# A change to a kernel

A Trainium2 kernel in Tile. Each change is traced through the code before it is run; then its result is given, and at the end why.

## The inputs

From the reference program:

~~~python
D_MODEL = 2048
BATCH = 1
SEQ = 128
DEPTH = 1
DEC_BATCH = 1
DEC_SEQ = 256
PAST_LEN = 128
GRID_W = 64
HEAD_DIM = 128
W_A = D_MODEL // 4
W_B = D_MODEL // 4
W_C = D_MODEL // 4
W_D = D_MODEL // 4
N_HEADS_A = W_A // HEAD_DIM
N_HEADS_B = W_B // HEAD_DIM
N_GROUPS_D = 4
GROUP_D = W_D // N_GROUPS_D
POOL_WINDOWS = (2, 4, 8, 16)
CHUNK_A = 64
CHUNK_B = 128
CONV_W = 3
D_FF = 5632
EPS = 1e-6
SPLIT_SIZES = (W_A,) * 5 + (W_B,) * 2 + (W_C,) * 3 + (W_D,)
D_IN = sum(SPLIT_SIZES)
SPLIT_POINTS = [int(v) for v in np.cumsum(SPLIT_SIZES)[:-1]]
kernel_name = 'hymba_style_diffusion_hgrn2_sgu_conv_pool_step'
_first_inputs = setup_inputs
_narrow_inputs = setup_inputs
~~~

The reference program's inputs, by name, type and shape:

~~~text
x_prompt: float32 [1, 128, 2048]
x_sample: float32 [1, 256, 2048]
c: float32 [1, 2048]
state_hgrn: float32 [1, 1, 2, 4, 128, 128]
c_ctx: float32 [2048]
w_ada: float32 [1, 2048, 12288]
b_ada: float32 [1, 12288]
norm_mix: float32 [1, 2048]
norm_ffn: float32 [1, 2048]
w_in: float32 [1, 2048, 5632]
lb_logits: float32 [1, 2, 512]
hgrn_norm: float32 [1, 512]
sgu_norm: float32 [1, 512]
w_sgu: float32 [1, 4, 128, 128]
b_sgu: float32 [1, 4, 128]
w_conv_c: float32 [1, 3, 512]
w_pool: float32 [1, 4, 128, 128]
pool_scale: float32 [1, 512]
w_out: float32 [1, 2048, 2048]
w_up: float32 [1, 2048, 11264]
w_conv_ffn: float32 [1, 3, 11264]
w_down: float32 [1, 5632, 2048]
norm_final: float32 [2048]
~~~

## The kernel

This version passes the check below.

~~~python
import numpy as np
import concourse.bass as bass
import concourse.tile as tile
from concourse import mybir
from concourse._compat import with_exitstack
F32 = mybir.dt.float32
F32R = mybir.dt.float32r
U8 = mybir.dt.uint8
AF = mybir.ActivationFunctionType
ALU = mybir.AluOpType
PSUM = bass.MemoryType.PSUM
P = 128
D = 2048
KD = D // P
T = 384
TP = 128
TS = 256
NG = 3
D_FF = 5632
GRID_W = 64
EPS = 1e-6
RANGES = ((0, TP, 0), (TP, T, 1))
WINDOWS = (2, 4, 8, 16)
LEVELS = (1, 2, 4, 8, 16, 32, 64)
PAD = 8
PW = PAD + TP + 2 * PAD + TS + PAD
OFF = (PAD, PAD + TP + 2 * PAD)
W_V, W_GBV, W_U, W_DX, W_CC, W_CH, W_CB, W_H0 = range(8)
N_WIN = 11
ROUNDS = ((0, 2), (2, 6), (6, 16))
ADA_PE = ((3, (0, 1)), (2, (1,)), (4, (0, 1)))
ADA_DVE = ((2, (0, 1)), (5, (0, 1, 2, 3)))
PARTS = ((0, 16), (16, 14), (30, 14))
SMALLS = (
    ("c", 32), ("norm_mix", 16), ("norm_ffn", 16), ("norm_final", 16), ("b_ada", 96),
    ("hgrn_norm", 4), ("sgu_norm", 4), ("pool_scale", 4), ("lb", 8),
    ("wcc", 12), ("wcf", 264),
)
T_DMA = 1.46
T_MM = 0.165
T_MM512 = 0.218
class Engine:
    def __init__(self, eng, pipe, key, fixed, slow, fast, quick):
        self._e, self._p, self._k = eng, pipe, key
        self._f, self._s, self._q, self._quick = fixed, slow, fast, quick
    def __getattr__(self, name):
        f = getattr(self._e, name)
        if name == "dma_start":
            return f
        rate = self._q if name in self._quick else self._s
        def call(*args, **kw):
            out = kw["out"] if "out" in kw else args[0]
            n = 1
            for d in out.shape[1:]:
                n *= d
            self._p.book(self._k, self._f + rate * n)
            return f(*args, **kw)
        return call
class Pipe:
    def __init__(self, nc, pools, look_dma, look_split, backlog):
        self.nc = nc
        self.V = Engine(nc.vector, self, "d", 0.075, 1.04e-3, 0.52e-3, ("tensor_copy", "tensor_scalar"))
        self.S = Engine(nc.scalar, self, "a", 0.14, 0.83e-3, 0.83e-3, ())
        self.pools = pools
        self.LD, self.LS = look_dma, look_split
        self.backlog = backlog
        self.chunks = []
        self.threads = []
        self.now = 0.0
        self.clock = {"d": 0.0, "a": 0.0, "q": 0.0}
        self.end = 0.0
    def add(self, **chunk):
        self.chunks.append(chunk)
    def book(self, key, cost):
        self.clock[key] = max(self.clock[key], self.now) + cost
        self.end = max(self.end, self.clock[key])
    def dma(self, c):
        raw = self.pools["raw"].tile([P, 1024], F32, tag="raw", name="raw")
        self.nc.sync.dma_start(raw, c["src"])
        c["raw"] = raw
        self.clock["q"] = max(self.clock["q"], self.now) + T_DMA
        c["there"] = self.clock["q"] + 2.0
    def split(self, c):
        if not c.get("split", True):
            return 0
        def gen():
            c["hi"] = self.pools["hi"].tile([P, 1024], F32R, tag="hi", name="whi")
            c["lo"] = self.pools["lo"].tile([P, 1024], F32R, tag="lo", name="wlo")
            self.S.copy(c["hi"], c["raw"])
            yield
            self.V.tensor_sub(c["lo"], c["raw"], c["hi"].bitcast(F32))
        c["gen"] = gen()
        self.threads.insert(sum(t[0] in self.splits for t in self.threads), [c["gen"], c["there"]])
        self.splits.append(c["gen"])
        return 1
    splits = []
    def spawn(self, gen, delay=0.0):
        self.threads.append([gen, self.clock[delay] + 0.1 if isinstance(delay, str) else self.now + delay])
    def start(self, gen):
        self.spawn(gen)
        self.step(self.threads[-1])
    def step(self, th):
        self.end = self.now
        try:
            wait = next(th[0])
        except StopIteration:
            self.threads.remove(th)
            if th[0] in self.splits:
                self.splits.remove(th[0])
            return False
        th[1] = self.clock[wait] + 0.1 if isinstance(wait, str) else max(self.end, self.now) + (wait or 0.1)
        return True
    def run_threads(self):
        for th in list(self.threads):
            own = th[0] in self.splits
            while th in self.threads and th[1] <= self.now and (own or max(self.clock["d"], self.clock["a"]) - self.now < self.backlog):
                self.step(th)
    def finish(self, gen=None):
        while True:
            left = [th for th in self.threads if gen is None or th[0] is gen]
            if not left:
                return
            for th in left:
                while self.step(th):
                    pass
    def run(self):
        n = len(self.chunks)
        nxt, ahead = 0, 0
        for i in range(-self.LD, n):
            if 0 <= i + self.LD < n:
                self.dma(self.chunks[i + self.LD])
            if i < -1:
                continue
            while nxt < min(n, max(i + 1, min(i + self.LD, n))) and ahead < self.LS + (i >= 0):
                ahead += self.split(self.chunks[nxt])
                nxt += 1
            if i < 0:
                continue
            c = self.chunks[i]
            ahead -= c.get("split", True)
            if c.get("pre"):
                c["pre"]()
            if self.now < c["there"]:
                self.now = c["there"]
                self.run_threads()
            if c.get("gen"):
                self.finish(c["gen"])
            for cost in c["mm"](c):
                self.now += cost
                self.run_threads()
            self.chunks[i] = None
@with_exitstack
def trunk(ctx, tc, a, o):
    nc = tc.nc
    const = ctx.enter_context(tc.tile_pool(name="const", bufs=1))
    wp = ctx.enter_context(tc.tile_pool(name="wp", bufs=1))
    sp = ctx.enter_context(tc.tile_pool(name="sp", bufs=20))
    hp = ctx.enter_context(tc.tile_pool(name="hp", bufs=1))
    tmp = ctx.enter_context(tc.tile_pool(name="tmp", bufs=2))
    psa = ctx.enter_context(tc.tile_pool(name="psa", bufs=5, space=PSUM))
    psm = ctx.enter_context(tc.tile_pool(name="psm", bufs=3, space=PSUM))
    class WPool:
        def __init__(self, bufs):
            self.bufs = bufs
        def tile(self, *args, **kw):
            return wp.tile(*args, bufs=self.bufs, **kw)
    pipe = Pipe(nc, {"raw": WPool(5), "hi": WPool(3), "lo": WPool(3)}, 5, 2, 2.5)
    V, S, G, PE, SY = pipe.V, pipe.S, nc.gpsimd, nc.tensor, nc.sync
    def slot(name, dtype=F32, shape=(P, 4, T)):
        return sp.tile(list(shape), dtype, tag="s", name=name)
    def row_tile(name):
        return tmp.tile([P, T], F32, name=name, tag="t", bufs=3)
    def wide(name):
        return hp.tile([P, 512], F32, name=name, tag="v2", bufs=4)
    def pair(name):
        return hp.tile([P, 2, T], F32, name=name, tag="kq", bufs=6)
    def acc(name):
        return psa.tile([P, 512], F32, tag="acc", name=name)
    def misc(name):
        return psm.tile([P, 512], F32, tag="m", name=name)
    def pe(cost, out, *args, **kw):
        PE.matmul(out, *args, **kw)
        pipe.now += cost
    n_small = sum(n for _, n in SMALLS)
    x = [slot(f"x{i}") for i in range(4)]
    sm = const.tile([P, n_small], F32, name="sm")
    posr = const.tile([P, 32], F32, name="posr")
    pos = wide("pos")
    misc_c = const.tile([P, 2 * P], F32, name="misc_c")
    def load_x(i, t, q):
        q.dma_start(t, a["xT"][i * 512:(i + 1) * 512].rearrange("(k p) t -> p k t", p=P))
    load_x(0, x[0], SY)
    SY.dma_start(posr, a["pos_r"].rearrange("p k c -> p (k c)"))
    SY.dma_start(sm, a["smalls"])
    S.dma_start(misc_c, a["misc"])
    load_x(1, x[1], SY)
    S.dma_start(pos, a["pos_c"].rearrange("p k c -> p (k c)"))
    load_x(2, x[2], SY)
    load_x(3, x[3], SY)
    ident = misc_c[:, 0:P]
    ones = misc_c[:, P:2 * P]
    one1 = misc_c[:, P:P + 1]
    at, off = {}, 0
    for name, n in SMALLS:
        at[name] = sm[:, off:off + n]
        off += n
    cvec = at["c"].rearrange("p (k v) -> p k v", v=2)
    b_ada = at["b_ada"].rearrange("p (i k) -> p i k", k=KD)
    wcc = at["wcc"].rearrange("p (m w) -> p m w", w=3)
    wcf = at["wcf"].rearrange("p (m w) -> p m w", w=3)
    eps = const.tile([P, 1], F32, name="eps")
    G.memset(eps, EPS)
    mhalf = const.tile([P, 4], F32, name="mhalf")
    G.memset(mhalf, -0.5)
    masks = const.tile([P, 8, P], U8, name="masks")
    mix = {}
    sqacc = const.tile([P, T], F32, name="sqacc")
    mods = const.tile([P, 6, KD, 2], F32, name="mods")
    def late_constants():
        for i in range(2):
            m = wide("mload")
            G.dma_start(m, a["masks"][:, 512 * i:512 * (i + 1)])
            V.tensor_copy(masks[:, 4 * i:4 * i + 4].rearrange("p l t -> p (l t)"), m)
    def mixer_weights():
        t = slot("mixw", shape=(P, 12, P))
        mix["wsT"], mix["wpl"], mix["bsg"] = t[:, 0:4], t[:, 4:8], t[:, 8:12]
        G.dma_start(mix["wsT"], a["w_sguT"].rearrange("h s p -> s h p"))
        G.dma_start(mix["wpl"], a["w_pool"].rearrange("g i o -> i g o"))
        G.dma_start(mix["bsg"], a["b_sgu"].rearrange("(o n) -> o n", o=1).to_broadcast([P, 512]).rearrange("q (h p) -> q h p", h=4))
    def mixer_state():
        mix["st0"] = slot("st0", shape=(P, 8, P))
        G.dma_start(mix["st0"], a["state"].rearrange("d h k v -> k (d h) v"))
    lb8 = at["lb"]
    lbt = const.tile([P, 4, 8], F32, name="lbt")
    V.tensor_max(lbt[:, 0], lb8, lb8)
    V.tensor_sub(lbt[:, 1], lb8, lbt[:, 0])
    S.activation(lbt[:, 2], lbt[:, 1], AF.Exp)
    V.reciprocal(lbt[:, 3], lbt[:, 2])
    V.tensor_mul(lbt[:, 2], lbt[:, 2], lbt[:, 3])
    lb = lbt[:, 0]
    V.tensor_sub(lb, lbt[:, 2], lbt[:, 2])
    omlb = lbt[:, 1]
    V.tensor_scalar(out=omlb, in0=lb, scalar1=-1.0, scalar2=1.0, op0=ALU.mult, op1=ALU.add)
    pick = const.tile([P, 64], F32, name="pick")
    G.memset(pick, 0.0)
    G.memset(pick[:, 31:32], 1.0)
    svp = const.tile([P, 64], F32, name="svp")
    V.memset(svp, 0.0)
    sv = svp[:, 0:2 * KD].rearrange("p (k v) -> p k v", v=2)
    S.activation(sv, cvec, AF.Silu)
    def mean_square_rows(ps, sq):
        for g in range(NG):
            pe(0.21, ps[:, g:g + 1], sq[:, g * P:(g + 1) * P], one1, start=True, stop=True)
    def rstd_of(ps, n, count, name):
        r = tmp.tile([P, n], F32, name=f"{name}_r")
        V.tensor_scalar(out=r, in0=ps[:, 0:n], scalar1=1.0 / count, scalar2=EPS, op0=ALU.mult, op1=ALU.add)
        q = tmp.tile([P, n], F32, name=f"{name}_q")
        G.tensor_tensor(out=q, in0=r, in1=mhalf[:, 0:n], op=ALU.pow)
        return q
    def diags(q):
        out = []
        for g in range(NG):
            dg = tmp.tile([P, P], F32, name="dg", bufs=3)
            V.tensor_scalar(out=dg, in0=ident, scalar1=q[:, g:g + 1], scalar2=None, op0=ALU.mult)
            out.append(dg)
        return out
    def broadcast_rows(dst, dgs):
        for g in range(NG):
            pe(0.22, dst[:, g * P:(g + 1) * P], ones, dgs[g], start=True, stop=True)
    bc1 = tmp.tile([P, T], F32, name="bc1", bufs=1)
    def add_pos(xt, i, pos, posr):
        lat = xt[:, :, TP:T].rearrange("p k (r c) -> p k r c", c=GRID_W)
        if i < 2:
            add = posr[:, 16 * i:16 * i + 16].rearrange("p (k c) -> p k c", c=4).unsqueeze(3).to_broadcast([P, 4, 4, GRID_W])
        else:
            add = pos[:, 256 * (i - 2):256 * (i - 1)].rearrange("p (k c) -> p k c", c=GRID_W).unsqueeze(2).to_broadcast([P, 4, 4, GRID_W])
        for k in range(4):
            V.tensor_add(lat[:, k], lat[:, k], add[:, k])
    n1 = {}
    def input_squares(i):
        add_pos(x[i], i, pos, posr)
        n1[i] = slot("sq0")
        S.activation(n1[i], x[i], AF.Square)
    def input_sums(i):
        if i == 0:
            n1["ps"] = misc("ps_n1")
        for k in range(4):
            PE.matmul(n1["ps"][:, 0:T], ones, n1[i][:, k], start=i == 0 and k == 0, stop=i == 3 and k == 3)
    def input_norm():
        v1 = row_tile("v1")
        S.activation(v1, n1["ps"][:, 0:T], AF.Sqrt, bias=eps, scale=1.0 / D)
        V.reciprocal(bc1, v1)
    def columns(ps, n, place):
        tr = tmp.tile([P, 8, 32], F32, name="tr")
        V.transpose(tr[:, 0:n].rearrange("p j c -> p (j c)"), ps[:, 0:32 * n])
        j0 = 0
        for i, k0, m in place:
            dst = mods[:, i, k0:k0 + m]
            V.tensor_add(dst, tr[:, j0:j0 + m, 0:2], b_ada[:, i, k0:k0 + m].unsqueeze(2).to_broadcast([P, m, 2]))
            if i in (1, 4):
                nm = at["norm_mix" if i == 1 else "norm_ffn"][:, k0:k0 + m]
                V.scalar_tensor_tensor(out=dst, in0=dst, scalar=1.0, in1=nm.unsqueeze(2).to_broadcast([P, m, 2]), op0=ALU.add, op1=ALU.mult)
            j0 += m
    ada_ps = {}
    def ada_pe(src, key, k0, nk, place, then=None):
        w = 256 // nk
        def mm(c):
            if k0 == 0:
                ada_ps[key] = misc("ps_ada")
            ps = ada_ps[key]
            raw = c["raw"].rearrange("p (k s n) -> p k s n", k=nk, s=4)
            for k in range(k0, k0 + nk):
                for s in range(4):
                    PE.matmul(ps[32 * s:32 * s + 32, 0:w], svp[:, 2 * k:2 * k + 32], raw[:, k - k0, s], start=k == 0, stop=k == KD - 1, tile_position=(0, 32 * s))
                yield 0.07 + w * 0.00167
            if k0 + nk == KD:
                def later():
                    columns(ada_ps.pop(key), w // 32, place)
                    yield
                    if then:
                        yield from then()
                pipe.spawn(later(), 0.2)
        return dict(src=src, mm=mm, split=False)
    def ada_mod_pe(i, halves=(0, 1)):
        return [ada_pe(a["w_ada_pe"][i - 2, h, k], (i, h), k, 1, [(i, 8 * h, 8)]) for h in halves for k in range(KD)]
    ada_acc = {}
    def ada_dve(i, q4, k2):
        def mm(c):
            raw = c["raw"].rearrange("p (k n) -> p k n", k=2)
            if k2 == 0:
                ada_acc[i, q4] = [wide("aacc0"), wide("aacc1")]
            t = ada_acc[i, q4]
            for kk in range(2):
                k = 2 * k2 + kk
                for v in range(2):
                    if k == 0:
                        V.tensor_scalar(out=t[v], in0=raw[:, kk], scalar1=sv[:, k, v:v + 1], scalar2=None, op0=ALU.mult)
                    else:
                        V.scalar_tensor_tensor(out=t[v], in0=raw[:, kk], scalar=sv[:, k, v:v + 1], in1=t[v], op0=ALU.mult, op1=ALU.add)
            if k2 == 7:
                def later():
                    ps = misc("ps_mod")
                    for v in range(2):
                        for s in range(4):
                            PE.matmul(ps[32 * s:32 * s + 32, 0:P], pick[:, 31 - v:63 - v], t[v][:, s * P:(s + 1) * P], start=v == 0, stop=v == 1, tile_position=(0, 32 * s))
                    pipe.now += 0.56
                    yield 0.4
                    columns(ps, 4, [(i, 4 * q4, 4)])
                pipe.spawn(later(), "d")
            yield 0.0
        return dict(src=a["w_ada_dve"][i - 2, q4, k2], mm=mm, split=False)
    def ada_mod_dve(i, q4s):
        return [ada_dve(i, q4, k2) for q4 in q4s for k2 in range(8)]
    def mm_a(out, wh, wl, xh, xl, first, last):
        PE.matmul(out, wh, xh, start=first, stop=False)
        PE.matmul(out, wh, xl, start=False, stop=False)
        PE.matmul(out, wl, xh, start=False, stop=last)
    def mm_b(out, xh, xl, wh, wl, first, last):
        PE.matmul(out, xh, wh, start=first, stop=False)
        PE.matmul(out, xh, wl, start=False, stop=False)
        PE.matmul(out, xl, wh, start=False, stop=last)
    def split_affine(src, hi, lo, A, B, bc):
        t = row_tile("ht")
        V.tensor_mul(t, src, bc)
        yield
        for t0, t1, v in RANGES:
            S.activation(t[:, t0:t1], t[:, t0:t1], AF.Identity, scale=A[:, v:v + 1], bias=B[:, v:v + 1])
        S.copy(hi, t)
        yield
        V.tensor_sub(lo, t, hi.bitcast(F32))
    def split_into(hi, lo, src):
        S.copy(hi, src)
        V.tensor_sub(lo, src, hi.bitcast(F32))
    hh, hl = [None] * 4, [None] * 4
    def h_slots(i, name):
        hh[i] = slot(f"{name}h{i}", F32R)
        hl[i] = slot(f"{name}l{i}", F32R)
    h_done = set()
    def h_make(j):
        if j % 4 == 0:
            h_slots(j // 4, "h")
        yield from split_affine(x[j // 4][:, j % 4], hh[j // 4][:, j % 4], hl[j // 4][:, j % 4], mods[:, 1, j], mods[:, 0, j], bc1)
        h_done.add(j)
    z = {}
    yh, yl = [None] * 4, [None] * 4
    ya = []
    def y_slots(i):
        yh[i] = slot(f"yh{i}", F32R)
        yl[i] = slot(f"yl{i}", F32R)
    def need_h(n):
        while not all(k in h_done for k in range(n)):
            for th in list(pipe.threads):
                pipe.step(th)
    def win_group(grp, rnd, evac):
        k_lo, k_hi = ROUNDS[rnd]
        token_major = grp in (W_V, W_GBV)
        n_acc, width = (NG, 512) if token_major else (4, T)
        accs = []
        out = []
        for k0 in range(k_lo, k_hi, 2):
            def pre(k0=k0):
                if rnd < 2 or grp == 0:
                    need_h(k0 + 2)
                if rnd == 2 and k0 == k_lo:
                    if grp == 0:
                        mixer_weights()
                    if grp == W_CC:
                        late_constants()
                    if grp == W_CB:
                        mixer_state()
            def mm(c, k0=k0):
                if k0 == k_lo:
                    accs.extend(acc(f"acc{m}") for m in range(n_acc))
                    if rnd == 0:
                        z[grp] = slot(f"z{grp}", shape=(P, n_acc, width))
                hi = c["hi"].rearrange("p (k n) -> p k n", k=2)
                lo = c["lo"].rearrange("p (k n) -> p k n", k=2)
                for m in range(n_acc):
                    w = slice(m * P, (m + 1) * P)
                    for kk in range(2):
                        k = k0 + kk
                        xh, xl = hh[k // 4][:, k % 4], hl[k // 4][:, k % 4]
                        if token_major:
                            mm_b(accs[m], xh[:, w], xl[:, w], hi[:, kk], lo[:, kk], k == k_lo, k == k_hi - 1)
                            yield 3 * T_MM512
                        else:
                            mm_a(accs[m][:, 0:T], hi[:, kk, w], lo[:, kk, w], xh, xl, k == k_lo, k == k_hi - 1)
                            yield 3 * T_MM
                    if k0 == k_hi - 2:
                        evac(z[grp], m, accs[m][:, 0:width])
            out.append(dict(src=a["w_in"][grp, k0 // 2], mm=mm, pre=pre))
        return out
    def ev_first(zt, m, t):
        S.copy(zt[:, m], t)
    def ev_add(zt, m, t):
        V.tensor_add(zt[:, m], t, zt[:, m])
    def ev_gbv(zt, m, t):
        ev_add(zt, m, t)
        S.activation(zt[:, m], zt[:, m], AF.Gelu_apprx_tanh)
        if m == NG - 1:
            ms = tmp.tile([P, 4], F32, name="ms")
            for g in range(NG):
                S.activation(wide("junk"), zt[:, g], AF.Square, accum_out=ms[:, g:g + 1])
            q = rstd_of(ms, NG, 512, "sg")
            for g in range(NG):
                S.activation(zt[:, g], zt[:, g], AF.Copy, scale=q[:, g:g + 1])
    def ev_u(zt, m, t):
        ev_add(zt, m, t)
        S.activation(zt[:, m], zt[:, m], AF.Gelu_apprx_tanh)
        if m == 3:
            pipe.spawn(sgu(zt), "a")
    def sgu(u):
        gb = z.pop(W_GBV)
        for h in range(4):
            ps = misc("ps_sgu")
            for g in range(NG):
                pe(0.22, ps[:, g * P:(g + 1) * P], gb[:, g, h * P:(h + 1) * P], mix["wsT"][:, h], start=True, stop=True)
            yield
            t = row_tile("sgt").rearrange("p (g t) -> p g t", g=NG)
            V.scalar_tensor_tensor(out=t, in0=ps[:, 0:T].rearrange("p (g t) -> p g t", g=NG), scalar=at["sgu_norm"][:, h:h + 1],
                                   in1=mix["bsg"][:, h].unsqueeze(1).to_broadcast([P, NG, P]), op0=ALU.mult, op1=ALU.add)
            V.tensor_mul(u[:, h], t.rearrange("p g t -> p (g t)"), u[:, h])
            yield
    def ev_dx(zt, m, t):
        ev_add(zt, m, t)
        if m == 3:
            pipe.spawn(pool(z.pop(W_DX)), "d")
    def pool(d):
        inv = slot("inv")
        G.dma_start(inv.rearrange("p m t -> p (m t)"), a["invcnt"].rearrange("(o n) -> o n", o=1).to_broadcast([P, 4 * T]))
        yield 3.0
        y_slots(3)
        for m in range(4):
            w = WINDOWS[m]
            pad = wide("padx")
            G.memset(pad[:, 0:PW], 0.0)
            for (t0, t1, v) in RANGES:
                S.copy(pad[:, OFF[v]:OFF[v] + t1 - t0], d[:, m, t0:t1])
            yield
            cur, nxt, step = pad, wide("pads"), 1
            while step < w:
                n = PW - 2 * step + 1
                V.tensor_add(nxt[:, 0:n], cur[:, 0:n], cur[:, step:step + n])
                cur, nxt, step = nxt, cur, 2 * step
                yield
            for (t0, t1, v) in RANGES:
                s0 = OFF[v] - w // 2
                V.tensor_mul(nxt[:, t0:t1], cur[:, s0:s0 + t1 - t0], inv[:, m, t0:t1])
            V.tensor_sub(d[:, m], nxt[:, 0:T], d[:, m])
            yield
            ps = misc("ps_pool")
            pe(0.65, ps[:, 0:T], mix["wpl"][:, m], d[:, m], start=True, stop=True)
            sc = at["pool_scale"][:, m:m + 1]
            S.activation(yh[3][:, m], ps[:, 0:T], AF.Identity, scale=sc)
            yield
            V.scalar_tensor_tensor(out=yl[3][:, m], in0=ps[:, 0:T], scalar=sc, in1=yh[3][:, m].bitcast(F32), op0=ALU.mult, op1=ALU.subtract)
            yield
    def conv3(dst, src, w, m):
        for (t0, t1, v) in RANGES:
            V.scalar_tensor_tensor(out=dst[:, t0 + 1:t1], in0=src[:, t0:t1 - 1], scalar=w[:, m, 0:1], in1=dst[:, t0 + 1:t1], op0=ALU.mult, op1=ALU.add)
            V.scalar_tensor_tensor(out=dst[:, t0:t1 - 1], in0=src[:, t0 + 1:t1], scalar=w[:, m, 2:3], in1=dst[:, t0:t1 - 1], op0=ALU.mult, op1=ALU.add)
    def ev_ch(zt, m, t):
        ev_add(zt, m, t)
        V.tensor_mul(z[W_CC][:, m], z[W_CC][:, m], zt[:, m])
        S.activation(zt[:, m], z[W_CC][:, m], AF.Copy, scale=wcc[:, m, 1:2])
        if m == 3:
            pipe.spawn(conv(z[W_CC], zt), "a")
    def conv(cc, yc):
        for m in range(4):
            conv3(yc[:, m], cc[:, m], wcc, m)
            yield
        z.pop(W_CC)
    def ev_cb(zt, m, t):
        ev_add(zt, m, t)
        if m == 3:
            def mul():
                yc = z[W_CH]
                for m in range(4):
                    V.tensor_mul(yc[:, m], yc[:, m], zt[:, m])
                    yield
                z.pop(W_CB)
            pipe.spawn(mul(), "d")
    def ev_head(zt, m, t, hd):
        ev_add(zt, m, t)
        if m in (1, 2):
            c = 4 * (m - 1) + hd
            S.activation(zt[:, m], zt[:, m], AF.Sigmoid)
            S.activation(zt[:, m], zt[:, m], AF.Identity, scale=omlb[:, c:c + 1], bias=lb[:, c:c + 1])
        if m == 3:
            S.activation(zt[:, m], zt[:, m], AF.Silu)
            pipe.spawn(hgrn(zt, hd), "a")
    so = o["state"]
    def hgrn(zt, hd):
        z.pop(W_H0 + hd)
        vt, st0 = z[W_V], mix["st0"]
        Q, F, B = zt[:, 0], zt[:, 1], zt[:, 2]
        wk = slot("hw")
        Vf, Vb, Uf, Ub = wk[:, 0], wk[:, 1], wk[:, 2], wk[:, 3]
        kq = pair("kq")
        KM, QM = kq[:, 0], kq[:, 1]
        S.activation(Vf, F, AF.Copy, scale=-1.0, bias=1.0)
        S.activation(Vb, B, AF.Copy, scale=-1.0, bias=1.0)
        V.tensor_mul(Uf, Q, F)
        V.tensor_mul(Ub, Q, B)
        yield
        V.tensor_add(KM, Vf, Vb)
        yield
        sc = Q.rearrange("p (g t) -> p g t", g=NG)
        def products(km, qm):
            ps = misc("ps_sc")
            for g in range(NG):
                s = slice(g * P, (g + 1) * P)
                pe(0.22, ps[:, s], km[:, s], qm[:, s], start=True, stop=True)
            return ps
        def merge(ps, lev):
            V.copy_predicated(sc, masks[:, lev].unsqueeze(1).to_broadcast([P, NG, P]), ps[:, 0:T].rearrange("p (g t) -> p g t", g=NG))
        def halves(ap, b):
            v = ap.rearrange("p (n two b) -> p n two b", two=2, b=b)
            return v[:, :, 0], v[:, :, 1]
        ps = products(KM, Q)
        yield
        merge(ps, 7)
        yield
        for lev, b in enumerate(LEVELS):
            n = T // (2 * b)
            (vf0, _), (_, vb1) = halves(Vf, b), halves(Vb, b)
            (_, uf1), (ub0, _) = halves(Uf, b), halves(Ub, b)
            (k0, k1), (q0, q1) = halves(KM, b), halves(QM, b)
            S.copy(k0, vf0)
            S.copy(k1, vb1)
            S.copy(q0, ub0)
            S.copy(q1, uf1)
            yield
            ps = products(KM, QM)
            (tf0, tf1), (tb0, tb1) = [[t[:, :, 0:1] for t in halves(y, b)] for y in (F, B)]
            V.tensor_mul(uf1, uf1, tf0.to_broadcast([P, n, b]))
            V.tensor_mul(vf0, vf0, tf1.to_broadcast([P, n, b]))
            V.tensor_mul(ub0, ub0, tb1.to_broadcast([P, n, b]))
            V.tensor_mul(vb1, vb1, tb0.to_broadcast([P, n, b]))
            V.tensor_mul(tf0, tf0, tf1)
            V.tensor_mul(tb0, tb0, tb1)
            yield
            merge(ps, lev)
            yield
        pt = misc("ps_vt")
        for i, (vv, g) in enumerate(((Vf, 0), (Vb, 0), (Vf, 1), (Vb, 2))):
            PE.transpose(pt[:, i * P:(i + 1) * P], vv[:, g * P:(g + 1) * P], ident)
        pipe.now += 0.8
        vT = wide("vT")
        S.copy(vT, pt)
        yield
        pS = misc("ps_st")
        for i, g in enumerate((0, 0, 1, 2)):
            pe(0.22, pS[:, i * P:(i + 1) * P], vT[:, i * P:(i + 1) * P], vt[:, g, hd * P:(hd + 1) * P], start=True, stop=True)
        sn = wide("sn")
        S.copy(sn[:, 0:2 * P], pS[:, 0:2 * P])
        G.dma_start(so[0:2, hd].rearrange("d k v -> k d v"), sn[:, 0:2 * P].rearrange("p (d v) -> p d v", d=2))
        yield
        for d, (tt, g) in enumerate(((F, 1), (B, 2))):
            V.scalar_tensor_tensor(out=sn[:, (2 + d) * P:(3 + d) * P], in0=st0[:, 4 * d + hd], scalar=tt[:, g * P:g * P + 1],
                                   in1=pS[:, (2 + d) * P:(3 + d) * P], op0=ALU.mult, op1=ALU.add)
        yield
        po = misc("ps_o")
        for g in range(NG):
            s = slice(g * P, (g + 1) * P)
            parts = [(vt[:, g, hd * P:(hd + 1) * P], sc[:, g])]
            if g == 1:
                parts += [(st0[:, hd], Uf[:, s]), (sn[:, 3 * P:4 * P], Ub[:, s])]
            if g == 2:
                parts += [(sn[:, 2 * P:3 * P], Uf[:, s]), (st0[:, 4 + hd], Ub[:, s])]
            for i, (l, r) in enumerate(parts):
                pe(0.22, po[:, s], l, r, start=i == 0, stop=i == len(parts) - 1)
        osb, o2 = KM, QM
        S.activation(o2, po[:, 0:T], AF.Square)
        S.copy(osb, po[:, 0:T])
        yield
        pm = misc("ps_ms")
        mean_square_rows(pm, o2)
        yield
        qn = rstd_of(pm, NG, P, "hg")
        yield 0.8
        dgs = diags(qn)
        yield
        pb = misc("ps_bc")
        broadcast_rows(pb, dgs)
        if not ya:
            ya.append(slot("ya"))
        V.tensor_mul(osb, osb, zt[:, 3])
        yield
        V.scalar_tensor_tensor(out=ya[0][:, hd], in0=osb, scalar=at["hgrn_norm"][:, hd:hd + 1], in1=pb[:, 0:T], op0=ALU.mult, op1=ALU.mult)
        yield
    def merge_streams(main, side, rate):
        due, side = 0.0, list(side)
        for c in main:
            pipe.add(**c)
            due += rate
            while due >= 1.0 and side:
                pipe.add(**side.pop(0))
                due -= 1.0
        return side
    def rounds(rnd, evac):
        return [c for g in range(N_WIN) for c in win_group(g, rnd, evac)]
    def ada_start(j2):
        def then():
            for t in h_make(2 * j2), h_make(2 * j2 + 1):
                yield from t
        return [ada_pe(a["w_ada_1"][j2, k2], (0, j2), 2 * k2, 2, [(0, 2 * j2, 2), (1, 2 * j2, 2)], then) for k2 in range(8)]
    for rnd, (k0, k1) in enumerate(ROUNDS):
        ada = [c for j2 in range(k0 // 2, k1 // 2) for c in ada_start(j2)]
        if rnd == 0:
            side = ada
        else:
            main = rounds(rnd - 1, ev_first if rnd == 1 else ev_add)
            side = merge_streams(main, ada, len(ada) / (len(main) - 1.0))
        for c in side:
            pipe.add(**c)
    evs = {W_V: ev_add, W_GBV: ev_gbv, W_U: ev_u, W_DX: ev_dx, W_CC: ev_add, W_CH: ev_ch, W_CB: ev_cb}
    last = []
    for g in range(N_WIN):
        last += win_group(g, 2, evs.get(g) or (lambda zt, m, t, hd=g - W_H0: ev_head(zt, m, t, hd)))
    side_dve = [c for i, q4s in ADA_DVE if i == 2 for c in ada_mod_dve(i, q4s)]
    side_pe = [c for i, hs in ADA_PE for c in ada_mod_pe(i, hs)]
    mixed = []
    while side_dve or side_pe:
        if side_dve:
            mixed.append(side_dve.pop(0))
        for _ in range(2):
            if side_pe:
                mixed.append(side_pe.pop(0))
    side2 = merge_streams(last, mixed, 1.2)
    x2 = [None] * 4
    def load_pos():
        P2["pos"] = wide("pos2")
        G.dma_start(P2["pos"], a["pos_c"].rearrange("p k c -> p (k c)"))
    P2 = {}
    def x_pos(i):
        add_pos(x2[i], i, P2["pos"], posr)
        yield
    def residual(t, m, gi):
        if gi == 2:
            pipe.finish(P2[m // 4])
        for t0, t1, v in RANGES:
            V.scalar_tensor_tensor(out=x2[m // 4][:, m % 4, t0:t1], in0=t[:, t0:t1], scalar=mods[:, gi, m, v:v + 1],
                                   in1=x2[m // 4][:, m % 4, t0:t1], op0=ALU.mult, op1=ALU.add)
    def squares(m):
        xt = x2[m // 4][:, m % 4]
        if m == 0:
            S.activation(sqacc, xt, AF.Square)
        else:
            sq = row_tile("sq")
            S.activation(sq, xt, AF.Square)
            V.tensor_add(sqacc, sqacc, sq)
    def split_y(i, src):
        y_slots(i)
        for m in range(4):
            split_into(yh[i][:, m], yl[i][:, m], src[:, m])
    def wout_group(q4, ks, first, last):
        accs = []
        out = []
        for n, k0 in enumerate(ks):
            def pre(n=n):
                if first and q4 == 0:
                    if n == 0:
                        split_y(2, z.pop(W_CH))
                        load_pos()
                        for i in range(4):
                            x2[i] = slot(f"xr{i}")
                            load_x(i, x2[i], G)
                            P2[i] = x_pos(i)
                            pipe.spawn(P2[i], 8.0 + 3.0 * i)
                    if n == 2:
                        split_y(1, z.pop(W_U))
                if last and q4 == 0 and n == 0:
                    pipe.finish()
                    split_y(0, ya.pop())
                    z.pop(W_V)
            def mm(c, n=n, k0=k0):
                if n == 0:
                    accs.extend(acc(f"acc{m}") for m in range(4))
                hi = c["hi"].rearrange("p (k n) -> p k n", k=2)
                lo = c["lo"].rearrange("p (k n) -> p k n", k=2)
                for m in range(4):
                    w = slice(m * P, (m + 1) * P)
                    for kk in range(2):
                        k = k0 + kk
                        mm_a(accs[m][:, 0:T], hi[:, kk, w], lo[:, kk, w], yh[k // 4][:, k % 4], yl[k // 4][:, k % 4],
                             n == 0 and kk == 0, n == len(ks) - 1 and kk == 1)
                        yield 3 * T_MM
                    if n == len(ks) - 1:
                        residual(accs[m], 4 * q4 + m, 2)
                        if last:
                            squares(4 * q4 + m)
            out.append(dict(src=a["w_out"][q4, k0 // 2], mm=mm, pre=pre))
        return out
    main = [c for q4 in range(4) for c in wout_group(q4, (12, 14, 8, 10, 4, 6), True, False)]
    side2 = merge_streams(main, side2, len(side2) / 22.0)
    for c in side2:
        pipe.add(**c)
    for q4 in range(4):
        for c in wout_group(q4, (0, 2), False, True):
            pipe.add(**c)
    gh, gl = {}, {}
    def norm_rows():
        ps = misc("ps_n2")
        mean_square_rows(ps, sqacc)
        dgs = diags(rstd_of(ps, NG, D, "n2"))
        bc = misc("ps_bc2")
        broadcast_rows(bc, dgs)
        S.copy(bc1, bc[:, 0:T])
        return bc1
    def make_h2():
        pipe.finish()
        bc = norm_rows()
        h_done.clear()
        def rest(k0):
            for k in range(k0, KD, 2):
                if hh2[k // 4] is None:
                    h_slots(k // 4, "h2")
                    hh2[k // 4] = True
                yield from split_affine(x2[k // 4][:, k % 4], hh[k // 4][:, k % 4], hl[k // 4][:, k % 4], mods[:, 4, k], mods[:, 3, k], bc)
                h_done.add(k)
        hh2 = [None] * 4
        for k0 in range(2):
            pipe.spawn(rest(k0))
    def g_slots(n):
        for i in range((n + 3) // 4):
            gh[i] = slot(f"gh{i}", F32R)
            gl[i] = slot(f"gl{i}", F32R)
    def up_group(part, i):
        b0, kb = PARTS[part][0] + 2 * i, 2 * i
        accs = []
        out = []
        for k2 in range(8):
            def pre(k2=k2):
                if k2 == 0 and i == 0:
                    if part == 0:
                        make_h2()
                    g_slots(PARTS[part][1])
                if part == 0 and i == 0:
                    need_h(min(2 * k2 + 4, KD))
            def mm(c, k2=k2):
                if k2 == 0:
                    accs.extend([acc("acc0"), None, acc("acc2"), None])
                    accs[1], accs[3] = acc("acc1"), misc("acc3")
                hi = c["hi"].rearrange("p (k n) -> p k n", k=2)
                lo = c["lo"].rearrange("p (k n) -> p k n", k=2)
                for m in (0, 2, 1, 3):
                    w = slice(m * P, (m + 1) * P)
                    for kk in range(2):
                        k = 2 * k2 + kk
                        mm_a(accs[m][:, 0:T], hi[:, kk, w], lo[:, kk, w], hh[k // 4][:, k % 4], hl[k // 4][:, k % 4], k == 0, k == KD - 1)
                        yield 3 * T_MM
                    if k2 == 7 and m >= 2:
                        pipe.start(glu(accs[m - 2][:, 0:T], accs[m][:, 0:T], b0 + m - 2, kb + m - 2))
            out.append(dict(src=a["w_up"][b0 // 2, k2], mm=mm, pre=pre))
        return out
    def glu(av, ag, blk, kb):
        p, c = pair("glu"), pair("up")
        yv, yg, cv, cg = p[:, 0], p[:, 1], c[:, 0], c[:, 1]
        S.copy(cv, av)
        S.copy(cg, ag)
        S.activation(yg, cg, AF.Copy, scale=wcf[:, 44 + blk, 1:2])
        S.activation(yv, cv, AF.Copy, scale=wcf[:, blk, 1:2])
        yield
        conv3(yg, cg, wcf, 44 + blk)
        yield
        S.activation(yg, yg, AF.Silu)
        conv3(yv, cv, wcf, blk)
        yield
        V.tensor_mul(yv, yv, yg)
        yield
        S.copy(gh[kb // 4][:, kb % 4], yv)
        yield
        V.tensor_sub(gl[kb // 4][:, kb % 4], yv, gh[kb // 4][:, kb % 4].bitcast(F32))
        yield
    def down_group(part, q4):
        b0, n = PARTS[part]
        accs = []
        out = []
        for k2 in range(n // 2):
            def pre(k2=k2):
                if q4 == 0 and k2 == n // 2 - 1:
                    pipe.finish()
            def mm(c, k2=k2):
                if k2 == 0:
                    accs.extend(acc(f"acc{m}") for m in range(4))
                hi = c["hi"].rearrange("p (k n) -> p k n", k=2)
                lo = c["lo"].rearrange("p (k n) -> p k n", k=2)
                for m in range(4):
                    w = slice(m * P, (m + 1) * P)
                    for kk in range(2):
                        k = 2 * k2 + kk
                        mm_a(accs[m][:, 0:T], hi[:, kk, w], lo[:, kk, w], gh[k // 4][:, k % 4], gl[k // 4][:, k % 4], k == 0, k == n - 1)
                        yield 3 * T_MM
                    if k2 == n // 2 - 1:
                        residual(accs[m], 4 * q4 + m, 5)
                        if part == len(PARTS) - 1:
                            squares(4 * q4 + m)
            out.append(dict(src=a["w_down"][q4, b0 // 2 + k2], mm=mm, pre=pre))
        return out
    g2 = [c for i, q4s in ADA_DVE if i == 5 for c in ada_mod_dve(i, q4s)]
    for part, (b0, n) in enumerate(PARTS):
        ups = [c for i in range(n // 2) for c in up_group(part, i)]
        if part == 0:
            for c in ups[:8]:
                pipe.add(**c)
            ups = ups[8:]
        g2 = merge_streams(ups, g2, 0.6)
        for q4 in range(4):
            for c in down_group(part, q4):
                pipe.add(**c)
    for i in range(4):
        input_squares(i)
    for i in range(3):
        input_sums(i)
    pipe.chunks[1]["pre"] = lambda: (input_sums(3), input_norm())
    pipe.run()
    pipe.finish()
    bc = norm_rows()
    for m in range(KD):
        xt = x2[m // 4][:, m % 4]
        V.scalar_tensor_tensor(out=xt, in0=xt, scalar=at["norm_final"][:, m:m + 1], in1=bc, op0=ALU.mult, op1=ALU.mult)
        if m % 2 == 1:
            SY.dma_start(o["yT"][(m - 1) * P:(m + 1) * P].rearrange("(k p) t -> p k t", p=P), x2[m // 4][:, m % 4 - 1:m % 4 + 1])
def _constants():
    f32 = np.float32
    quarter = D // 4
    freq = np.exp(-np.log(f32(10000.0)) * np.arange(quarter, dtype=f32) / f32(quarter)).astype(f32)
    r = np.arange(TS // GRID_W, dtype=f32)[None, :] * freq[:, None]
    c = np.arange(GRID_W, dtype=f32)[None, :] * freq[:, None]
    pr = np.concatenate([np.sin(r), np.cos(r)], 0).astype(f32)
    pc = np.concatenate([np.sin(c), np.cos(c)], 0).astype(f32)
    s, t = np.arange(P)[:, None], np.arange(P)[None, :]
    masks = np.zeros((P, 8, P), f32)
    for i, b in enumerate(LEVELS):
        masks[:, i] = (s // (2 * b) == t // (2 * b)) & (s // b != t // b)
    masks[:, 7] = s == t
    inv = np.zeros((4, T), f32)
    for m, w in enumerate(WINDOWS):
        for t0, t1, _ in RANGES:
            n = t1 - t0
            pos = np.arange(n)
            cnt = np.clip(pos + w // 2, 0, n) - np.clip(pos - w // 2, 0, n)
            inv[m, t0:t1] = f32(1.0) / cnt.astype(f32)
    mi = np.zeros((P, 2 * P), f32)
    mi[:, 0:P] = np.eye(P)
    mi[:, P:2 * P] = 1.0
    def tiles(v):
        return np.ascontiguousarray(v.reshape(8, P, -1).transpose(1, 0, 2))
    return {"pos_r": tiles(pr), "pos_c": tiles(pc), "masks": masks.reshape(P, 8 * P), "invcnt": inv.reshape(-1), "misc": mi}
def _chunks(w, nk, cols):
    k = w.shape[0] // P
    out = []
    for cs in cols:
        g = np.concatenate([w[:, c0:c1] for c0, c1 in cs], 1)
        out.append(g.reshape(k // nk, nk, P, -1).transpose(0, 2, 1, 3).reshape(k // nk, P, -1))
    return np.stack(out)
def _weights(i):
    def cut(n, width, base=0):
        return [[(base + c, base + c + width)] for c in range(0, n, width)]
    def strips(nk, cols, tiles):
        c = _chunks(wa, nk, cols)
        return c.reshape(*c.shape[:3], nk, tiles, 4, 32).swapaxes(4, 5).reshape(c.shape)
    wa, wi, wo, wu, wd = (np.asarray(i[n])[0] for n in ("w_ada", "w_in", "w_out", "w_up", "w_down"))
    q, v, ff, fb, g, u, gbv, cb, cc, ch, dx = (512 * n for n in range(11))
    win = [[(c, c + 512)] for c in (v, gbv, u, dx, cc, ch, cb)]
    win += [[(c + h * P, c + (h + 1) * P) for c in (q, ff, fb, g)] for h in range(4)]
    up = [[(b, b + 256), (D_FF + b, D_FF + b + 256)] for b in range(0, D_FF, 256)]
    return {
        "w_ada_1": strips(2, [[(s * D + j, s * D + j + 256) for s in range(2)] for j in range(0, D, 256)], 4),
        "w_ada_pe": np.stack([strips(1, cut(D, 1024, m * D), 8) for m in range(2, 6)]),
        "w_ada_dve": np.stack([strips(2, cut(D, 512, m * D), 4) for m in range(2, 6)]),
        "w_in": _chunks(wi, 2, win),
        "w_out": _chunks(wo, 2, cut(D, 512)),
        "w_up": _chunks(wu, 2, up),
        "w_down": _chunks(wd, 2, cut(D, 512)),
    }
def _layout(i):
    def col(v):
        v = np.asarray(v).reshape(-1)
        return v.reshape(-1, P).T
    xT = np.concatenate([np.asarray(i["x_prompt"])[0], np.asarray(i["x_sample"])[0]], 0).T
    cc = np.stack([np.asarray(i["c_ctx"]), np.asarray(i["c"])[0]], -1)
    parts = {
        "c": cc.reshape(KD, P, 2).transpose(1, 0, 2).reshape(P, 32),
        "norm_mix": col(i["norm_mix"]), "norm_ffn": col(i["norm_ffn"]), "norm_final": col(i["norm_final"]),
        "b_ada": col(i["b_ada"]), "hgrn_norm": col(i["hgrn_norm"]), "sgu_norm": col(i["sgu_norm"]),
        "pool_scale": col(i["pool_scale"]), "lb": col(i["lb_logits"]),
        "wcc": np.asarray(i["w_conv_c"])[0].reshape(3, 4, P).transpose(2, 1, 0).reshape(P, 12),
        "wcf": np.asarray(i["w_conv_ffn"])[0].reshape(3, 88, P).transpose(2, 1, 0).reshape(P, 264),
    }
    sm = np.concatenate([parts[n] for n, _ in SMALLS], 1)
    out = {
        "smalls": sm, "xT": xT,
        "state": np.asarray(i["state_hgrn"])[0, 0],
        "w_sguT": np.asarray(i["w_sgu"])[0].transpose(0, 2, 1),
        "b_sgu": np.asarray(i["b_sgu"]).reshape(-1),
        "w_pool": np.asarray(i["w_pool"])[0],
    }
    out.update(_weights(i))
    out.update(_constants())
    return {n: np.ascontiguousarray(v) for n, v in out.items()}
def kernel(**inputs):
    import concourse.bacc as bacc
    from concourse.bass_utils import run_bass_kernel_spmd
    nc = bacc.Bacc("TRN2", target_bir_lowering=False, num_devices=1)
    arrays = _layout(inputs)
    ins = {n: nc.dram_tensor(f"in_{n}", v.shape, mybir.dt.from_np(v.dtype), kind="ExternalInput").ap() for n, v in arrays.items()}
    outs = {
        "yT": nc.dram_tensor("out_yT", (D, T), F32, kind="ExternalOutput").ap(),
        "state": nc.dram_tensor("out_state", (2, 4, P, P), F32, kind="ExternalOutput").ap(),
    }
    with tile.TileContext(nc) as tc, tc.manual_schedule():
        trunk(tc, ins, outs)
    r = run_bass_kernel_spmd(nc, [{f"in_{n}": v for n, v in arrays.items()}], core_ids=[0])
    got = r.results[0]
    y = got["out_yT"].T
    st = got["out_state"]
    return (np.ascontiguousarray(y[:TP])[None], np.ascontiguousarray(y[TP:])[None], st.reshape(1, 1, 2, 4, P, P))
~~~

## The check

Each version is built for the chip and then run in the instruction-level simulator with its race detector on. The run must end, and the outputs must be finite and agree with the reference within bounds. A version can fail by a data race, a semaphore race, a deadlock, NaN or inf, wrong values, a read of memory that it has not written, or a refusal by the build. The simulator fills memory that was never written with NaN and refuses most reads of bytes that still belong to an earlier tile. Tile gives a tile its slot at its first write; tiles of one tag take their slots in the order in which the code first writes them, while other ready work may be reordered; a deadlock over slots is found when the kernel is built.

## Change 1, to the kernel above

~~~diff
--- before.py
+++ after.py
@@ -30,6 +30,7 @@
 ROUNDS = ((0, 2), (2, 6), (6, 16))
 ADA_PE = ((3, (0, 1)), (2, (1,)), (4, (0, 1)))
 ADA_DVE = ((2, (0, 1)), (5, (0, 1, 2, 3)))
+START_DVE = (3, 5, 6, 7)
 PARTS = ((0, 16), (16, 14), (30, 14))
 SMALLS = (
     ("c", 32), ("norm_mix", 16), ("norm_ffn", 16), ("norm_final", 16), ("b_ada", 96),
@@ -67,7 +68,7 @@
         self.chunks = []
         self.threads = []
         self.now = 0.0
-        self.clock = {"d": 0.0, "a": 0.0, "q": 0.0}
+        self.clock = {"d": 0.0, "a": 0.0, "q": 12.0}
         self.end = 0.0
     def add(self, **chunk):
         self.chunks.append(chunk)
@@ -75,7 +76,7 @@
         self.clock[key] = max(self.clock[key], self.now) + cost
         self.end = max(self.end, self.clock[key])
     def dma(self, c):
-        raw = self.pools["raw"].tile([P, 1024], F32, tag="raw", name="raw")
+        raw = self.pools["spare" if c.get("spare") else "raw"].tile([P, 1024], F32, tag="raw", name="raw")
         self.nc.sync.dma_start(raw, c["src"])
         c["raw"] = raw
         self.clock["q"] = max(self.clock["q"], self.now) + T_DMA
@@ -125,12 +126,12 @@
                     pass
     def run(self):
         n = len(self.chunks)
-        nxt, ahead = 0, 0
-        for i in range(-self.LD, n):
-            if 0 <= i + self.LD < n:
-                self.dma(self.chunks[i + self.LD])
-            if i < -1:
-                continue
+        nxt, ahead, loaded = 0, 0, 0
+        spare = sum(bool(c.get("spare")) for c in self.chunks)
+        for i in range(-1, n):
+            while loaded < min(n, max(i + 1, spare) + self.LD):
+                self.dma(self.chunks[loaded])
+                loaded += 1
             while nxt < min(n, max(i + 1, min(i + self.LD, n))) and ahead < self.LS + (i >= 0):
                 ahead += self.split(self.chunks[nxt])
                 nxt += 1
@@ -164,7 +165,10 @@
             self.bufs = bufs
         def tile(self, *args, **kw):
             return wp.tile(*args, bufs=self.bufs, **kw)
-    pipe = Pipe(nc, {"raw": WPool(5), "hi": WPool(3), "lo": WPool(3)}, 5, 2, 2.5)
+    class Spare:
+        def tile(self, shape, dtype, tag, name):
+            return sp.tile(shape, dtype, tag="s", name=name)
+    pipe = Pipe(nc, {"spare": Spare(), "raw": WPool(5), "hi": WPool(3), "lo": WPool(3)}, 5, 2, 2.5)
     V, S, G, PE, SY = pipe.V, pipe.S, nc.gpsimd, nc.tensor, nc.sync
     def slot(name, dtype=F32, shape=(P, 4, T)):
         return sp.tile(list(shape), dtype, tag="s", name=name)
@@ -318,18 +322,18 @@
                     columns(ada_ps.pop(key), w // 32, place)
                     yield
                     if then:
-                        yield from then()
+                        then()
                 pipe.spawn(later(), 0.2)
         return dict(src=src, mm=mm, split=False)
     def ada_mod_pe(i, halves=(0, 1)):
         return [ada_pe(a["w_ada_pe"][i - 2, h, k], (i, h), k, 1, [(i, 8 * h, 8)]) for h in halves for k in range(KD)]
     ada_acc = {}
-    def ada_dve(i, q4, k2):
+    def ada_dve(src, key, k2, place, then=None):
         def mm(c):
             raw = c["raw"].rearrange("p (k n) -> p k n", k=2)
             if k2 == 0:
-                ada_acc[i, q4] = [wide("aacc0"), wide("aacc1")]
-            t = ada_acc[i, q4]
+                ada_acc[key] = [wide("aacc0"), wide("aacc1")]
+            t = ada_acc[key]
             for kk in range(2):
                 k = 2 * k2 + kk
                 for v in range(2):
@@ -345,12 +349,15 @@
                             PE.matmul(ps[32 * s:32 * s + 32, 0:P], pick[:, 31 - v:63 - v], t[v][:, s * P:(s + 1) * P], start=v == 0, stop=v == 1, tile_position=(0, 32 * s))
                     pipe.now += 0.56
                     yield 0.4
-                    columns(ps, 4, [(i, 4 * q4, 4)])
+                    columns(ps, 4, place)
+                    yield
+                    if then:
+                        then()
                 pipe.spawn(later(), "d")
             yield 0.0
-        return dict(src=a["w_ada_dve"][i - 2, q4, k2], mm=mm, split=False)
+        return dict(src=src, mm=mm, split=False)
     def ada_mod_dve(i, q4s):
-        return [ada_dve(i, q4, k2) for q4 in q4s for k2 in range(8)]
+        return [ada_dve(a["w_ada_dve"][i - 2, q4, k2], (i, q4), k2, [(i, 4 * q4, 4)]) for q4 in q4s for k2 in range(8)]
     def mm_a(out, wh, wl, xh, xl, first, last):
         PE.matmul(out, wh, xh, start=first, stop=False)
         PE.matmul(out, wh, xl, start=False, stop=False)
@@ -642,13 +649,16 @@
         return [c for g in range(N_WIN) for c in win_group(g, rnd, evac)]
     def ada_start(j2):
         def then():
-            for t in h_make(2 * j2), h_make(2 * j2 + 1):
-                yield from t
-        return [ada_pe(a["w_ada_1"][j2, k2], (0, j2), 2 * k2, 2, [(0, 2 * j2, 2), (1, 2 * j2, 2)], then) for k2 in range(8)]
+            for j in (2 * j2, 2 * j2 + 1):
+                pipe.spawn(h_make(j))
+        place = [(0, 2 * j2, 2), (1, 2 * j2, 2)]
+        if j2 in START_DVE:
+            return [ada_dve(a["w_ada_1"][j2, k2], (0, j2), k2, place, then) for k2 in range(8)]
+        return [ada_pe(a["w_ada_1"][j2, k2], (0, j2), 2 * k2, 2, place, then) for k2 in range(8)]
     for rnd, (k0, k1) in enumerate(ROUNDS):
         ada = [c for j2 in range(k0 // 2, k1 // 2) for c in ada_start(j2)]
         if rnd == 0:
-            side = ada
+            side = [dict(c, spare=True) for c in ada]
         else:
             main = rounds(rnd - 1, ev_first if rnd == 1 else ev_add)
             side = merge_streams(main, ada, len(ada) / (len(main) - 1.0))
@@ -683,13 +693,16 @@
             V.scalar_tensor_tensor(out=x2[m // 4][:, m % 4, t0:t1], in0=t[:, t0:t1], scalar=mods[:, gi, m, v:v + 1],
                                    in1=x2[m // 4][:, m % 4, t0:t1], op0=ALU.mult, op1=ALU.add)
     def squares(m):
-        xt = x2[m // 4][:, m % 4]
-        if m == 0:
-            S.activation(sqacc, xt, AF.Square)
-        else:
+        def gen():
+            xt = x2[m // 4][:, m % 4]
+            if m == 0:
+                S.activation(sqacc, xt, AF.Square)
+                return
             sq = row_tile("sq")
             S.activation(sq, xt, AF.Square)
+            yield
             V.tensor_add(sqacc, sqacc, sq)
+        pipe.spawn(gen(), "d")
     def split_y(i, src):
         y_slots(i)
         for m in range(4):
@@ -747,17 +760,17 @@
         bc = misc("ps_bc2")
         broadcast_rows(bc, dgs)
         S.copy(bc1, bc[:, 0:T])
-        return bc1
+        return bc, bc1
     def make_h2():
         pipe.finish()
-        bc = norm_rows()
+        bc_ps, bc = norm_rows()
         h_done.clear()
         def rest(k0):
             for k in range(k0, KD, 2):
                 if hh2[k // 4] is None:
                     h_slots(k // 4, "h2")
                     hh2[k // 4] = True
-                yield from split_affine(x2[k // 4][:, k % 4], hh[k // 4][:, k % 4], hl[k // 4][:, k % 4], mods[:, 4, k], mods[:, 3, k], bc)
+                yield from split_affine(x2[k // 4][:, k % 4], hh[k // 4][:, k % 4], hl[k // 4][:, k % 4], mods[:, 4, k], mods[:, 3, k], bc_ps[:, 0:T] if k < 2 else bc)
                 h_done.add(k)
         hh2 = [None] * 4
         for k0 in range(2):
@@ -856,10 +869,10 @@
     pipe.chunks[1]["pre"] = lambda: (input_sums(3), input_norm())
     pipe.run()
     pipe.finish()
-    bc = norm_rows()
+    bc_ps, bc = norm_rows()
     for m in range(KD):
         xt = x2[m // 4][:, m % 4]
-        V.scalar_tensor_tensor(out=xt, in0=xt, scalar=at["norm_final"][:, m:m + 1], in1=bc, op0=ALU.mult, op1=ALU.mult)
+        V.scalar_tensor_tensor(out=xt, in0=xt, scalar=at["norm_final"][:, m:m + 1], in1=bc_ps[:, 0:T] if m == 0 else bc, op0=ALU.mult, op1=ALU.mult)
         if m % 2 == 1:
             SY.dma_start(o["yT"][(m - 1) * P:(m + 1) * P].rearrange("(k p) t -> p k t", p=P), x2[m // 4][:, m % 4 - 1:m % 4 + 1])
 def _constants():
~~~

### Trace

1. The hunks, in order:
 - `START_DVE = (3, 5, 6, 7)` is a new constant.
 - `clock["q"]` starts at 12.0. This is bookkeeping only, but it steers emission order.
 - `dma` may take `raw` from pool "spare", which is `sp`, tag "s", 20 slots.
 - `run` loads up to `max(i + 1, spare) + LD` chunks.
 - `Spare` is a new class.
 - `then()` becomes a plain call in `ada_pe`. `ada_dve` takes src, key, place and then; its accumulators are two `wide` tiles, tag "v2", 4 buffers.
 - `ada_start` spawns two `h_make` threads (tag "t", 3 buffers; tag "s") and sends j2 = 3, 5, 6, 7 through the DVE path.
 - Round 0 ada chunks become spare.
 - `squares` becomes a spawned thread (tag "t", `sqacc`).
 - `norm_rows` also returns its PSUM tile (tag "m", 3 banks), which is read for k < 2 and for m == 0.

2. Loading. Round 0 is j2 = 0, so there are 8 spare chunks. At i = -1 the bound is max(0, 8) + 5 = 13: chunks 0 to 7 come from "s" and 8 to 12 fill the five `raw` buffers. At i = 7 the bound is still 13. At i = 8 it is 14, so chunk 13 = i + 5 takes chunk 8's slot. From there the distance is the old one, and the sync queue alone waits for that slot. This closes.

3. Tag "s". Up front there are x 4 + squares 4 + spare 8 = 16, and h0 and l0 make 18. Spare tiles need 4096 B against a 6144 B slot, so no space is added. The spare tiles are read by chunks 0 to 7 before any `z` slot is written. Later, the worst point is x3 + 8 h + 11 z = 20, which fits once x2 has been read by `h_make(11)`.

4. PSUM operand. `V.tensor_mul(t, src, bc)` and the final `scalar_tensor_tensor` now have one PSUM input and one SBUF input. The Trainium skill's PSUM page allows VectorE one tensor input from PSUM. `broadcast_rows` writes all 384 columns first. This closes.

5. `squares`. For m = 0 the generator writes `sqacc` and returns; threads step in list order, so m = 0 precedes the adds. `make_h2` and the end both call `pipe.finish()` before `norm_rows` reads `sqacc`. This closes.

6. `h_make` ordering. `h_make(1)` needs `hh[0]`, set when `h_make(0)` first steps. Spawn order is j then j + 1, and both `run_threads` and `need_h` walk the list in order. This closes as Python.

7. DVE path data. `w_ada_1` is laid out by `strips(2, ..., 4)`: [k2][P][nk, s, tile, 32], 512 columns per k. This is the form `w_ada_dve` uses with four tiles, and `columns(ps, 4, place)` has 2 + 2 columns for (0, 2*j2) and (1, 2*j2). The values are right.

8. Question: when is `later` for j2 = 5 emitted, relative to the accumulators of j2 = 7? It is spawned with delay "d", and a non-split thread steps in `run_threads` only if `max(self.clock["d"], self.clock["a"]) - self.now < self.backlog`, with backlog 2.5.
 - Round 2 has 22 main chunks (`rounds(1, ...)`, two per window) and 40 ada chunks, at 40 / 21 = 1.9 ada per main.
 - `now` is paced by DMA: 2.9 * 1.46 = about 4.2 per main; the matmuls (about 4.0) add no more.
 - Booked DVE work per main in a DVE stretch is split subtraction 0.075 + 1024 * 1.04e-3 = 1.14; evacuation about 1.9 every second main = 0.95; ada 1.9 chunks * four 512-wide ops of about 0.6 = about 4.5. The sum is about 6.6.
 - So the lead of clock "d" over `now` grows by about 2.35 per main. Nothing feeds "d" back into `now`.

9. First trips. j2 = 3 covers about 4.2 mains and builds a lead near 10. j2 = 4 stays on PE, so DVE gets about 2.1 per 4.2 and the lead drains to near zero; `later` of 3, and that of 4, can run. Middle: j2 = 5 raises the lead to about 10; its `later` is due at that clock. j2 = 6 raises it to about 20. When `now` reaches the due time the lead is about 15, above 2.5, so the thread does not step. Last: j2 = 7 starts with a lead near 20, and `later` of 5 and of 6 have still emitted nothing.

10. Buffers then. `ada_acc[key] = [wide("aacc0"), wide("aacc1")]` with "v2" `bufs=4`: j2 = 5 holds two and j2 = 6 holds two. The first write of aacc0 for j2 = 7 needs a slot of j2 = 5, whose last readers are the `pick` matmuls inside its `later`. Those come only when `need_h(12)`, in the third chunk of window 0 of the last round, steps every thread. By then ada (2, 0) has also opened two accumulators: eight tiles over four buffers.

11. Question: can those matmuls overtake? VectorE stops at aacc0 of j2 = 7. The split subtractions `V.tensor_sub(c["lo"], ...)` of the following mains stand behind it. PE matmuls of those mains need `lo` and stand before the `pick` matmuls in PE order. The Trainium skill's TensorE page says MATMULs stay in program order and only LDWEIGHTS is pulled ahead, so hardware does not rescue a queue emitted this way. The kernel is built under `tc.manual_schedule()`, and its whole thread machinery sets order by emission. If emission order is kept per engine, V waits for PE and PE waits for V. If the builder moved the ready `pick` matmuls ahead, the cycle would open; the lines do not show it doing so.

12. Raw slots tighten it: chunks of j2 = 7 cannot be consumed, so five `raw` buffers fill and the sync queue stops too.

13. A second cycle of the same kind appears at `need_h(12)`. The `later` threads of 5, 6 and 7 step in the same passes, each spawning two `h_make` threads, so six threads emit `V.tensor_mul(t, ...)` before any emits `V.tensor_sub(lo, t, ...)`. Tag "t" has 3 buffers. The fourth multiply waits for a release that needs a subtraction later in the same VectorE order. The old code ran `yield from` in sequence within each j2.

14. Weighing. Data, shapes, PSUM operands and spare slots close. Two slot cycles, over "v2" and "t", follow from emission order on VectorE and PE. They would be met as a deadlock over slots when the kernel is built. The remaining doubt is how far the builder reorders ready work under manual scheduling. The forecast is a deadlock.

Verdict before the run: it deadlocks (chance of passing: 29 in 100).

### Result

The version deadlocked.

~~~text
DeadlockException: Deadlock detected!
Tile raw_1727 (needed by I-1728, InstDMACopy from kernel.py::80) is waiting for a slot of tag 'raw' (without tag= or offset=, a tile's tag is its name) of pool 'wp' (bufs=5); all of that tag's slots are held by raw_1641, raw_1647, raw_1681, raw_1687, raw_1693.
Tile aacc0_1729 (needed by I-1731, InstTensorScalarPtr from kernel.py::58) is waiting for a slot of tag 'v2' of pool 'hp' (bufs=4); all of that tag's slots are held by aacc0_1320, aacc0_1546, aacc1_1321, aacc1_1547.
If the tiles on a line above must be live at the same time, raise bufs= for their tag or give some of them another tag.
  line 966, in kernel: with tile.TileContext(nc) as tc, tc.manual_schedule():
~~~

## Trying a fix

Steps 8 to 12 found it: aacc0_1729 is most likely j2 = 7's, 1320/1321 and 1546/1547 those of 5 and 6, their `later` unemitted; raw_1727 is the consequence of step 12. Earlier closing is needed; step 13's "t" hazard and `squares` are bounded too.

~~~diff
--- before.py
+++ after.py
@@ -307,4 +307,8 @@
             j0 += m
     ada_ps = {}
+    started = []
+    def launch(gen, delay):
+        started.append(gen)
+        pipe.spawn(gen, delay)
     def ada_pe(src, key, k0, nk, place, then=None):
         w = 256 // nk
@@ -324,5 +328,5 @@
                     if then:
                         then()
-                pipe.spawn(later(), 0.2)
+                launch(later(), 0.2)
         return dict(src=src, mm=mm, split=False)
     def ada_mod_pe(i, halves=(0, 1)):
@@ -333,5 +337,10 @@
             raw = c["raw"].rearrange("p (k n) -> p k n", k=2)
             if k2 == 0:
+                pipe.now = max(pipe.now, pipe.clock["d"])
                 ada_acc[key] = [wide("aacc0"), wide("aacc1")]
+            if k2 == 4:
+                for gen in started:
+                    pipe.finish(gen)
+                started.clear()
             t = ada_acc[key]
             for kk in range(2):
@@ -354,5 +363,5 @@
                     if then:
                         then()
-                pipe.spawn(later(), "d")
+                launch(later(), "d")
             yield 0.0
         return dict(src=src, mm=mm, split=False)
@@ -650,6 +659,8 @@
     def ada_start(j2):
         def then():
-            for j in (2 * j2, 2 * j2 + 1):
-                pipe.spawn(h_make(j))
+            def both():
+                for j in (2 * j2, 2 * j2 + 1):
+                    yield from h_make(j)
+            launch(both(), 0.0)
         place = [(0, 2 * j2, 2), (1, 2 * j2, 2)]
         if j2 in START_DVE:
@@ -693,4 +704,5 @@
             V.scalar_tensor_tensor(out=x2[m // 4][:, m % 4, t0:t1], in0=t[:, t0:t1], scalar=mods[:, gi, m, v:v + 1],
                                    in1=x2[m // 4][:, m % 4, t0:t1], op0=ALU.mult, op1=ALU.add)
+    squaring = []
     def squares(m):
         def gen():
@@ -703,5 +715,8 @@
             yield
             V.tensor_add(sqacc, sqacc, sq)
-        pipe.spawn(gen(), "d")
+        if len(squaring) > 2:
+            pipe.finish(squaring.pop(0))
+        squaring.append(gen())
+        pipe.spawn(squaring[-1], "d")
     def split_y(i, src):
         y_slots(i)
~~~

At `k2 == 4` every earlier `later` and the `h_make` pair it starts are emitted, so the next group opens with at most one older accumulator pair: four "v2" tiles. One thread per j2 holds one "t" tile, and x2 is read before h12 is written. Clearing the VectorE lead at each opening keeps threads from starving. The risk is the shifted emission in the last round, where tags "s" and "m" are nearly full. Chance of passing: 66 in 100.

The patched version passed the check.

The pass agrees with the cause: the sweep emits the `later` of every `ada_dve` column except possibly the newest one's before the next accumulator pair opens, so at most one older pair is open then. The patched version was not run on a chip. No run tested the sweep, `pipe.clock["d"]`, `both()` or `squaring` hunks alone. The VectorE lead is cleared only at an opening and can grow again within a group, so the sweep is what guarantees the bound. The patch gives up the two separate `h_make` threads per column, and the sweep at `k2 == 4` also covers columns outside the start. Columns on `ada_pe` are swept only by a later `ada_dve` group.

## Why change 1 failed

The deciding rule comes from the code and the message: "v2" has four slots, a column takes two, and a pair is freed only after the `pick` matmuls in its `later`. So at most one older pair may be open when the next is first written.

In the first kernel all start columns used `ada_pe`; `ada_dve` chunks came one in three beside PE chunks, or at rate 0.6.

On a chip. The build stops while the instructions are being ordered, so no program exists and nothing reaches a chip.

The trace in hindsight. Steps 8 to 12 decided it and give the right cause. The lead in steps 8 and 9 is an estimate, and the message does not say which columns held the slots. The result settles step 11's doubt: the `pick` matmuls were not moved ahead.

Step 13's "t" cycle is not in the message and no run tested it alone; the patched version runs the two `h_make` calls of a column in sequence.

To carry over. When accumulators opened eagerly are released by a deferred thread gated on a modelled backlog, count how many can be open before that thread's readers are emitted, and compare it with the tag's `bufs`.
